# A change to a kernel

A Trainium2 kernel in raw Bass for eight cores. Each change is traced through the code before it is run; then its result is given, and at the end why.

## The inputs

From the reference program:

~~~python
D_MODEL = 1024
BATCH = 8
SEQ = 2048
DEPTH = 1
MLA_HEADS = 8
MLA_NOPE = 64
MLA_ROPE = 32
MLA_V = 64
Q_LORA = 384
KV_LORA = 256
ROPE_THETA = 10000.0
SWA_HEADS = 8
SWA_KV_HEADS = 2
SWA_HEAD_DIM = 64
WINDOW = 128
Q_BLOCK = 128
D_FF = 4 * D_MODEL
EPS = 1e-6
MIX_WIDTH = MLA_HEADS * MLA_V + SWA_HEADS * SWA_HEAD_DIM
SWA_Q_COLS = SWA_HEADS * SWA_HEAD_DIM
SWA_KV_COLS = SWA_KV_HEADS * SWA_HEAD_DIM
IN_COLS = Q_LORA + KV_LORA + MLA_ROPE + SWA_Q_COLS + 2 * SWA_KV_COLS
N_MOD = 6
kernel_name = "hybrid_mla_swa_sink_alibi_sqrelu_adaln"
def setup_inputs(seed: int = 0) -> dict:
    key = jax.random.key(seed)
    ks = jax.random.split(key, 20)
    n = jax.random.normal
    f32 = jnp.float32
    return {
        "x": n(ks[0], (BATCH, SEQ, D_MODEL), f32),
        "c": n(ks[1], (BATCH, D_MODEL), f32),
        "w_ada": n(ks[2], (DEPTH, D_MODEL, N_MOD * D_MODEL), f32) * D_MODEL ** -0.5,
        "b_ada": n(ks[3], (DEPTH, N_MOD * D_MODEL), f32) * 0.02,
        "norm_mix_g": 1.0 + 0.05 * n(ks[4], (DEPTH, D_MODEL), f32),
        "w_in": n(ks[5], (DEPTH, D_MODEL, IN_COLS), f32) * D_MODEL ** -0.5,
        "g_qa": 1.0 + 0.05 * n(ks[6], (DEPTH, Q_LORA), f32),
        "w_qb": n(ks[7], (DEPTH, Q_LORA, MLA_HEADS, MLA_NOPE + MLA_ROPE), f32) * Q_LORA ** -0.5,
        "g_kva": 1.0 + 0.05 * n(ks[8], (DEPTH, KV_LORA), f32),
        "w_kvb": n(ks[9], (DEPTH, KV_LORA, MLA_HEADS, MLA_NOPE + MLA_V), f32) * KV_LORA ** -0.5,
        "sinks": 0.5 * n(ks[10], (DEPTH, SWA_HEADS), f32),
        "w_o": n(ks[11], (DEPTH, MIX_WIDTH, D_MODEL), f32) * MIX_WIDTH ** -0.5,
        "norm_mlp_g": 1.0 + 0.05 * n(ks[12], (DEPTH, D_MODEL), f32),
        "w_up": n(ks[13], (DEPTH, D_MODEL, D_FF), f32) * D_MODEL ** -0.5,
        "w_down": n(ks[14], (DEPTH, D_FF, D_MODEL), f32) * D_FF ** -0.5,
        "final_g": 1.0 + 0.05 * n(ks[15], (D_MODEL,), f32),
    }
~~~

## The kernel

This version passes the check below. Parts that the changes do not touch are left out, as marked.

~~~python
import numpy as np
import concourse.bass as bass
import concourse.mybir as mybir
from concourse.bass_utils import run_bass_kernel_spmd
from contextlib import ExitStack
F32 = mybir.dt.float32
BF16 = mybir.dt.bfloat16
ALU = mybir.AluOpType
AF = mybir.ActivationFunctionType
T = 2048
D = 1024
NT = 16
KC = 8
NG = 4
EPS = 1e-6
NEG = -1.0e6
PH_ALL = "sa012x3yce"
def _sz(dt):
    return 2 if dt == BF16 else 4
class Alloc:
    def __init__(self, name, lo, hi, phases):
        self.name, self.lo, self.hi, self.phases = name, lo, hi, phases
        self.bufs = []
        self.overl = []
class Buf:
    __slots__ = ("name", "alloc", "w", "r", "dsem", "dcnt")
    def __init__(self, name, alloc=None):
        self.name, self.alloc = name, alloc
        self.w = None
        self.r = []
        self.dsem = None
        self.dcnt = 0
        if alloc is not None:
            alloc.bufs.append(self)
class Op:
    __slots__ = ("eng", "fn", "deps", "sig", "cnt", "dma", "dbuf", "dval")
    def __init__(self, eng, fn):
        self.eng, self.fn = eng, fn
        self.deps = []
        self.sig = False
        self.cnt = 0
        self.dma = False
        self.dbuf = None
        self.dval = 0
class Sched:
    ENGS = ["pe", "act", "dve", "pool", "sp"]
    def __init__(self):
        self.ops = {e: [] for e in self.ENGS}
        self.final = []
    def _add_dep(self, op, d, kind):
        if d is None or d is op:
            return
        if (not d.dma) and d.eng == op.eng:
            if op.eng == "pe" or op.eng == "sp":
                return
        op.deps.append((d, d.dbuf.dcnt if d.dma else 0))
# ... lines 57 to 74 left out
    def op(self, eng, fn, r=(), w=()):
        o = Op(eng, fn)
        self._collect(o, r, w)
        self.ops[eng].append(o)
        return o
    def dma(self, q, fn, key, r=(), w=()):
        o = Op(q, fn)
        o.dma = True
        o.dbuf = key
        self._collect(o, r, w)
        key.dcnt += 16
        o.dval = key.dcnt
        self.ops[q].append(o)
        return o
    def emit(self, nc, es, block, handles):
        sem_budget = [0]
        def newsem(name):
            sem_budget[0] += 1
            return es.enter_context(nc.semaphore(name))
# ... lines 94 to 114 left out
        def run(e, h):
            seen = {}
            for o in self.ops[e]:
                need = {}
                for (d, dv) in o.deps:
                    if d.dma:
                        k, v = d.dbuf.dsem, dv
                    else:
                        k, v = esem[d.eng], d.cnt
                    kk = k.num
                    if seen.get(kk, 0) >= v:
                        continue
                    if kk not in need or need[kk][1] < v:
                        need[kk] = (k, v)
                for kk, (k, v) in need.items():
                    h.wait_ge(k, v)
                    seen[kk] = v
                ins = o.fn(h)
                if o.dma:
                    ins.then_inc(o.dbuf.dsem, 16)
                elif o.sig:
                    ins.then_inc(esem[e], 1)
            if e == "sp":
                fin = {}
                for o in self.final:
                    kk = o.dbuf.dsem.num
                    if kk not in fin or fin[kk][1] < o.dval:
                        fin[kk] = (o.dbuf.dsem, o.dval)
                for kk, (k, v) in fin.items():
                    h.wait_ge(k, v)
        @block.tensor
        def _(h):
            run("pe", h)
        @block.scalar
        def _(h):
            run("act", h)
        @block.vector
        def _(h):
            run("dve", h)
        @block.gpsimd
        def _(h):
            run("pool", h)
        @block.sync
        def _(h):
            run("sp", h)
class Arena:
    def __init__(self, nbytes, plan):
        self.nbytes, self.plan = nbytes, plan
        self.allocs = []
        self.t = None
    def alloc(self, name, nbytes, phases):
        nbytes = (nbytes + 63) // 64 * 64
        lo = self.plan[name] if self.plan is not None else 0
        a = Alloc(name, lo, lo + nbytes, phases)
        if self.plan is not None:
            for o in self.allocs:
                if o.lo < a.hi and a.lo < o.hi:
                    assert not set(o.phases) & set(a.phases), (o.name, a.name)
                    o.overl.append(a)
                    a.overl.append(o)
        self.allocs.append(a)
        return a
    def ap(self, a, shape, dtype, byte_off=0, p0=0):
# ... lines 178 to 184 left out
        if dtype != BF16:
            v = v.bitcast(dtype)
        if len(shape) == 3:
            v = v.rearrange("p (a b) -> p a b", a=shape[1], b=shape[2])
        elif len(shape) == 4:
            v = v.rearrange("p (a b c) -> p a b c", a=shape[1], b=shape[2], c=shape[3])
        return v
def place(asked, nbytes):
    rnd = np.random.RandomState(1)
    for attempt in range(6000):
        amp = 0.5 + 2.0 * (attempt % 4)
        keys = [(a.phases == PH_ALL, (a.hi - a.lo) * (len(a.phases) if attempt % 3 == 2 else 1) * (1.0 + amp * rnd.rand())) for a in asked]
        cut = rnd.randint(2, len(PH_ALL))
        done, plan = [], {}
        for i in sorted(range(len(asked)), key=lambda i: keys[i], reverse=True):
            a = asked[i]
            size = a.hi - a.lo
            busy = sorted((l, h) for l, h, ph in done if ph & set(a.phases))
            if attempt % 2 and PH_ALL.index(a.phases[0]) >= cut:
                lo = nbytes - size
                for l, h in sorted(busy, key=lambda b: -b[1]):
# ... lines 206 to 219 left out
            plan[a.name] = lo
        if len(plan) == len(asked):
            return plan
    raise RuntimeError("no placement found")
SBUF_BYTES = 207 * 1024
def build_program(plan=None):
    nc = bass.Bass("TRN2", target_bir_lowering=False)
    S = Sched()
    AR = Arena(SBUF_BYTES, plan)
    def din(name, shape, dt=F32):
        return nc.dram_tensor(name, list(shape), dt, kind="ExternalInput").ap()
    xt_d = din("xt", [NG * 128, KC * 512])
    cols_d = din("cols", [128, 96])
    wada_d = din("wada", [24 * 128, 2048])
# ... lines 234 to 244 left out
    out_d = nc.dram_tensor("out", [NG * 128, KC * 512], F32, kind="ExternalOutput").ap()
    es = ExitStack()
    with es:
        AR.t = es.enter_context(nc.sbuf_tensor("arena", [128, AR.nbytes // 2], BF16))
        PS = es.enter_context(nc.psum_tensor("ps", [128, 8, 512], F32))
        bankb = [Buf(f"bank{i}") for i in range(8)]
        def bk(i, rows=None, cols=None):
            r0, r1 = rows if rows else (0, 128)
            c0, c1 = cols if cols else (0, 512)
            return PS[r0:r1, i, c0:c1]
        def region(name, shape, dtype, phases):
            free = 1
            for s in shape[1:]:
                free *= s
            a = AR.alloc(name, free * _sz(dtype), phases)
            return a, AR.ap(a, shape, dtype)
        def tile1(name, shape, dtype, phases):
            a, v = region(name, shape, dtype, phases)
            return v, Buf(name, a)
        IDENTB, bIDENT = tile1("identb", [128, 128], BF16, PH_ALL)
        ONESB, bONES = tile1("onesb", [128, 128], BF16, PH_ALL)
        EPSC, bEPS = tile1("epsc", [128, 1], F32, PH_ALL)
        a_MOD, MODCOL = region("modcol", [128, 48], F32, PH_ALL)
        bMOD = [Buf(f"mod{j}", a_MOD) for j in range(24)]
        COLS, bCOLS = tile1("cols", [128, 96], F32, PH_ALL)
        CCOL, BADA, GQKV, SINK = COLS[:, 0:8], COLS[:, 8:56], COLS[:, 80:85], COLS[:, 88:96]
        GCOLS = COLS[:, 56:80].rearrange("p (a b) -> p a b", a=3, b=8)
        GC1, bGC1 = tile1("gc1", [128, 8], F32, PH_ALL)
        GC2, bGC2 = tile1("gc2", [128, 8], F32, PH_ALL)
        SILU, bSILU = tile1("silu", [128, 8], BF16, PH_ALL)
        SHC, bSHC = tile1("shc", [128, 8, 2], BF16, PH_ALL)
        SHL, bSHL = tile1("shl", [128, 8], F32, PH_ALL)
        BCOL, bBCOL = tile1("bcol", [128, 16], F32, PH_ALL)
        BTMP, bBTMP = tile1("btmp", [128, 16, 2], F32, PH_ALL)
        SK8, bSK8 = tile1("sk8", [128, 8], F32, PH_ALL)
        H2T, bH2 = [], []
        WUP, bWUP, WDN, bWDN = [], [], [], []
        def mlp_weights(pu, pd):
            i = len(WUP)
            v, b = tile1(f"WUP{i}", [128, 8, 1024], BF16, pu)
            WUP.append(v)
            bWUP.append(b)
            v, b = tile1(f"WDN{i}", [128, 8, 1024], BF16, pd)
            WDN.append(v)
            bWDN.append(b)
        mlp_weights("ce", "ce")
        for g in range(NG):
            a, v = region(f"H2T{g}", [128, 8, 512], BF16, "ce")
            H2T.append(v)
            bH2.append([Buf(f"H2T{g}_{k}", a) for k in range(8)])
        SQ2, bSQ2 = [], []
        NSQ2 = 12
        for i in range(NSQ2):
            v, b = tile1(f"SQ2{i}", [128, 512], BF16, "3yce")
            SQ2.append(v)
            bSQ2.append(b)
        ACC2, bACC2 = tile1("ACC2", [128, 512], F32, "e")
        RX2, bRX2 = tile1("RX2", [128, 512], F32, "ce")
        TMP, bTMP = [], []
        for i in range(2):
            v, b = tile1(f"TMP{i}", [128, 512], F32, "ce")
            TMP.append(v)
            bTMP.append(b)
        MIXT, bMIXT = [], []
        for g in range(NG):
            a, v = region(f"MIXT{g}", [128, 8, 512], BF16, "012x3yc"[(0, 1, 2, 4)[g]:])
            MIXT.append(v)
            bMIXT.append([Buf(f"MIXT{g}_{c}", a) for c in range(4)] + [[Buf(f"MIXT{g}_s{n}", a) for n in range(4)]])
        X1T, bX1, bX1D = [], [], []
        for g in range(NG):
            a, v = region(f"X1T{g}", [128, 8, 512], F32, ("3yce", "yce", "ce", "ce")[g])
            X1T.append(v)
            bX1.append([Buf(f"X1T{g}_{k}", a) for k in range(8)])
            bX1D.append(Buf(f"X1D{g}", a))
        WO, bWO = tile1("WO", [128, 8, D], BF16, "3yc")
        mlp_weights("e", "e")
        UT, bUT = [], []
        for i in range(2):
            a, v = region(f"UT{i}", [128, 8, 512], BF16, "e")
            UT.append(v)
            bUT.append([Buf(f"UT{i}_{f}", a) for f in range(8)])
        K_, bK, V_E0, bV, bVones = [], [], [], [], []
        for g in range(NG):
            ph = ("a012x3y", "012x3y", "12x3y", "x3y")[g]
            a, v = region(f"K{g}", [128, 8, 512], BF16, ph)
            K_.append(v)
            bK.append([[Buf(f"K{g}_{h}n", a), Buf(f"K{g}_{h}p", a)] for h in range(8)])
# ... lines 332 to 335 left out
        a_SWK, SWK = region("SWK", [128, T], BF16, "a012x3y")
        bSWK = [Buf(f"SWK{g}", a_SWK) for g in range(NG)]
        a_SWV = AR.alloc("SWV", 16 * 192 * 2, "sa012x3y")
        bSWV = [Buf(f"SWV{t}", a_SWV) for t in range(NT)]
# ... lines 340 to 359 left out
        NQ = 12
# ... lines 361 to 379 left out
        NSQ = 6
# ... lines 381 to 396 left out
        TK = [LATF[:, i, :] for i in range(2)]
# ... lines 398 to 418 left out
        PSTR = AR.nbytes // 2
        arena_handle = AR.t
        def rap(off, dims, parts=128):
            return bass.AP(tensor=arena_handle, offset=off, ap=[[PSTR, parts]] + [list(d) for d in dims])
        def v_tile_out(t):
            return rap(V_E0[t // 4] + (t % 4) * 768, [[192, 4], [128, 2], [1, 64]])
        def vaug(t, h):
            return rap(V_E0[t // 4] + (t % 4) * 768 + (h // 2) * 192 + (0 if h % 2 == 0 else 64), [[1, 128]])
        def swv_tile_out(t):
            return rap(SWV_E0 + t * 192, [[128, 2], [1, 64]])
        def swvaug(t, kv):
            return rap(SWV_E0 + t * 192 + (0 if kv == 0 else 64), [[1, 128]])
        def bcast_row(d_ap, n):
            return bass.AP(tensor=d_ap.tensor, offset=d_ap.offset, ap=[[0, 128], [1, n]])
        def mm(bank, rows, cols, lhsT, rhs, start, stop, r):
            S.op("pe", lambda h: h.matmul(bk(bank, rows, cols), lhsT=lhsT, rhs=rhs, start=start, stop=stop),
                 r=r, w=[bankb[bank]])
        def rstd_rows(bank, dst, bdst, nf):
            S.op("act", lambda h: h.activation(out=dst, in_=bk(bank), func=AF.Ln, scale=1.0 / nf, bias=EPSC),
                 r=[bankb[bank], bEPS], w=[bdst])
            S.op("act", lambda h: h.activation(out=dst, in_=dst, func=AF.Exp, scale=-0.5), r=[bdst], w=[bdst])
        def copy_on(eng, out, in_, r, w):
            if eng == "act":
                S.op("act", lambda h: h.activation(out=out, in_=in_, func=AF.Copy), r=r, w=w)
            else:
                S.op(eng, lambda h: h.tensor_copy(out=out, in_=in_), r=r, w=w)
        def ada_dma(n2, slot):
            S.dma("pool", lambda h: h.dma_start(out=WAD[slot].rearrange("p a b -> p (a b)"),
                                                in_=wada_d[n2 * 128:(n2 + 1) * 128, :]), bWAD[slot], w=[bWAD[slot]])
        def ada_items(n2, slot, bank, nxt=None):
            items = []
            for half in range(2):
                def go(half=half):
                    for k in range(8):
                        mm(bank, None, (half, half + 1), WAD[slot][:, k, half * 128:(half + 1) * 128], SILU[:, k:k + 1],
                           k == 0, k == 7, [bSILU, bWAD[slot]])
                    if half == 1:
                        S.op("dve", lambda h: h.tensor_tensor(out=MODCOL[:, 2 * n2:2 * n2 + 2], in0=bk(bank, None, (0, 2)),
                                                              in1=BADA[:, 2 * n2:2 * n2 + 2], op=ALU.add),
                             r=[bankb[bank], bCOLS], w=[bMOD[n2]])
                        if nxt is not None:
                            ada_dma(nxt, slot)
                items.append(go)
            return items
        sq_ctr = [0]
        def x_dma(G, after=()):
            for i in range(2):
                S.dma("sp", lambda h, i=i: h.dma_start(
                    out=XT[:, 4 * i:4 * i + 4, :].rearrange("p a b -> p (a b)"),
                    in_=xt_d[G * 128:(G + 1) * 128, i * 2048:(i + 1) * 2048]), bXD[i], r=list(after),
                      w=[bXD[i]] + bXT[4 * i:4 * i + 4])
        def x_square(k):
            S.op("act", lambda h: h.activation(out=SQX[k], in_=XT[:, k, :], func=AF.Square),
                 r=[bXD[k // 4], bXT[k]], w=[bSQX[k]])
        def x_sum(k, bank):
            mm(bank, None, None, ONESB, SQX[k], k == 0, k == 7, [bONES, bSQX[k]])
            if k == 7:
                rstd_rows(bank, RX, bRX, D)
        def x_scale(k):
            S.op("dve", lambda h: h.scalar_tensor_tensor(out=HT[:, k, :], in0=XT[:, k, :], scalar=GC1[:, k:k + 1],
                                                         in1=RX, op0=ALU.mult, op1=ALU.mult),
                 r=[bXD[k // 4], bXT[k], bRX, bGC1], w=[bHT[k]])
        class Rot:
            def __init__(self, banks):
                self.banks, self.i = banks, 0
            def next(self):
                b = self.banks[self.i % len(self.banks)]
                self.i += 1
                return b
        hold = [None]
        def group(rot, rows, cols, pairs, after):
            st = {}
            items = []
            n = len(pairs)
            for i, (l, rr_, bufs) in enumerate(pairs):
                def go(i=i, l=l, rr_=rr_, bufs=bufs):
                    if i == 0:
                        st["b"] = rot.next()
                    mm(st["b"], rows, cols, l, rr_, i == 0, i == n - 1, bufs)
                    if i == n - 1:
                        if hold[0] is None:
                            after(st["b"])
                        else:
                            hold[0].append(lambda: after(st["b"]))
                items.append(go)
            return items
        def proj(rot, blk, after):
            return group(rot, None, None, [(WIN[blk][:, k, :], HT[:, k, :], [bWIN[blk], bHT[k]]) for k in range(8)], after)
        def it(fs, cost=1.0, tag=None):
            return [(cost, f, tag if i == len(fs) - 1 else None) for i, f in enumerate(fs)]
        def swa_streams(G, rot):
            def plus(eng, out, in_, m, r, w):
                if eng == "act":
                    S.op("act", lambda h: h.activation(out=out, in_=in_, func=AF.Identity, bias=BCOL[:, m:m + 1]), r=r + [bBCOL], w=w)
                else:
                    S.op("dve", lambda h: h.tensor_scalar(out=out, in0=in_, scalar1=BCOL[:, m:m + 1], scalar2=None, op0=ALU.add),
                         r=r + [bBCOL], w=w)
            def swk_after(b):
                plus("act" if G == 0 else "dve", SWK[:, G * 512:(G + 1) * 512], bk(b), 5, [bankb[b]], [bSWK[G]])
            def swq_after(c4):
                def f(b):
                    plus("act" if c4 % 2 == 0 or G == 0 else "dve", SWQ[:, :, c4, :],
                         bk(b).rearrange("p (a b) -> p a b", a=4, b=128), 6 + c4, [bankb[b]], [bSWQ[c4]])
                return f
            def swv_after(t):
                def f(b):
                    S.op("dve", lambda h: h.tensor_tensor(
                        out=swv_tile_out(t), in0=bk(b, None, (0, 128)).rearrange("p (a b) -> p a b", a=2, b=64),
                        in1=BIASV.rearrange("p (a b) -> p a b", a=2, b=64), op=ALU.add), r=[bankb[b], bBIASV], w=[bSWV[t]])
                return f
# ... lines 529 to 537 left out
        def ada_stream(n2, rot):
            nxt = n2 + 2 if n2 + 2 < 24 else None
            st = {}
            def half(i):
                if i == 0:
                    st["it"] = ada_items(n2, n2 % 2, rot.next(), nxt)
                st["it"][i]()
            return [(2.5, lambda: half(0), None), (2.5, lambda: half(1), None)]
        def pool_sum(acc, bacc, sqs, bsqs, i, n):
            if i == 0:
                return
            first = (sqs[0], [bsqs[0]]) if i == 1 else (acc, [bacc])
            out = (sqs[1], [bsqs[1]]) if i == n - 1 else (acc, [bacc])
            S.op("pool", lambda h: h.tensor_tensor(out=out[0], in0=first[0], in1=sqs[1], op=ALU.add),
                 r=first[1] + [bsqs[1]], w=out[1])
        square_items = [(2.0, lambda k=k: x_square(k), None) for k in range(8)]
        def x_sum_stream(rot):
            st = {}
            def go(k):
                if k == 0:
                    st["b"] = rot.next()
                x_sum(k, st["b"])
            return it([lambda k=k: go(k) for k in range(8)])
        def csx_load(G):
            S.dma("sp", lambda h: h.dma_start(out=CSX, in_=csx_d[:, G * 512:(G + 1) * 512]), bCSX, w=[bCSX])
# ... lines 563 to 565 left out
                def f(b):
                    s = sq_ctr[0] % NSQ
                    sq_ctr[0] += 1
                    lat[m] = s
                    if m < 2:
                        S.op("act", lambda h: h.activation(out=LATF[:, m, :], in_=bk(b), func=AF.Identity, bias=BCOL[:, m:m + 1]),
                             r=[bankb[b], bBCOL], w=[bLF[m]])
                    else:
                        S.op("act", lambda h: h.activation(out=QRAW[:, m - 2, :], in_=bk(b), func=AF.Identity,
                                                           scale=GQKV[:, m - 2:m - 1], bias=BCOL[:, 10 + m:11 + m]),
                             r=[bankb[b], bCOLS, bBCOL], w=[bQR[m - 2]])
                    S.op("act", lambda h: h.activation(out=SQ[s], in_=bk(b), func=AF.Square, bias=BCOL[:, m:m + 1]),
                         r=[bankb[b], bBCOL], w=[bSQ[s]])
# ... lines 579 to 583 left out
                    def go(j=j, m=m):
                        if j == 0:
                            st["b"] = rot.next()
                        mm(st["b"], None, None, ONESB, SQ[lat[m]], j == 0, j == len(ms) - 1, [bONES, bSQ[lat[m]]])
                        if j == len(ms) - 1:
                            rstd_rows(st["b"], RR[i], bRR[i], nf)
                            then()
                    out.append(go)
                return out
            def kv_norm():
                for m in range(2):
                    S.op("dve", lambda h, m=m: h.scalar_tensor_tensor(out=KVN[:, m, :], in0=LATF[:, m, :], scalar=GQKV[:, 3 + m:4 + m],
                                                                      in1=RR[0], op0=ALU.mult, op1=ALU.mult),
                         r=[bLF[m], bRR[0], bCOLS], w=[bKN[m]])
            def q_norm():
                S.op("dve", lambda h: h.tensor_tensor(out=CSX, in0=CSX, in1=RR[1], op=ALU.mult),
                     r=[bCSX, bRR[1]], w=[bCSX])
            def rope_after(b):
                for i in range(2):
                    r0 = 64 + 32 * i
                    S.op("dve", lambda h, i=i, r0=r0: h.scalar_tensor_tensor(
                        out=TK[i][64:96, :], in0=bk(b, (r0, r0 + 32)), scalar=BCOL[r0:r0 + 32, 10:11], in1=CSX[r0:r0 + 32, :],
                        op0=ALU.add, op1=ALU.mult), r=[bankb[b], bCSX, bBCOL], w=[bTK[i]])
            def rope_add():
                for i in range(2):
                    r0 = 64 + 32 * i
                    S.op("dve", lambda h, r0=r0: h.tensor_tensor(out=KPE[r0:r0 + 32, :], in0=TK[0][64:96, :],
                                                                in1=TK[1][64:96, :], op=ALU.add),
                         r=bTK, w=[bKPE])
            def rope_copy(h0):
                for hh in range(h0, h0 + 4):
                    S.op("dve", lambda h, hh=hh: h.tensor_copy(out=K_[G][64:128, hh, :], in_=KPE[64:128, :]),
                         r=[bKPE], w=[bK[G][hh][1]])
            def k_after(hp):
                def f(b):
                    for half in range(2):
                        hh = 2 * hp + half
                        copy_on("dve" if half and G > 0 else "act", K_[G][0:64, hh, :], bk(b, (half * 64, half * 64 + 64)),
                                [bankb[b]], [bK[G][hh][0]])
                return f
            def v_after(t):
                def f(b):
                    copy_on("dve", v_tile_out(t), bk(b).rearrange("p (a b c) -> p a b c", a=4, b=2, c=64),
                            [bankb[b]], [bV[G][t % 4]])
                return f
            def q_after(hh):
                qs = (G * 8 + hh) % NQ
                def f(b):
                    S.op("dve", lambda h: h.tensor_tensor(out=QG[qs], in0=bk(b), in1=CSX, op=ALU.mult),
                         r=[bankb[b], bCSX], w=[bQG[qs]])
                return f
            def v_ones():
                S.op("pool", lambda h: h.memset(rap(V_E0[G] + 64, [[192, 16], [1, 64]]), 1.0), w=[bVones[G]])
# ... lines 637 to 649 left out
        def run_items(items):
            for _, f, _ in items:
                f()
# ... lines 653 to 658 left out
        first = [4, 5, 6, 7, 0, 1, 2, 3]
        def win_dma(blk):
            S.dma("pool", lambda h: h.dma_start(out=WIN[blk].rearrange("p a b -> p (a b)"),
                                                in_=win_d[blk * 128:(blk + 1) * 128, :]), bWIN[blk], w=[bWIN[blk]])
# ... lines 663 to 740 left out
        def bias_v(bank):
            for k in range(8):
                for i in range(2):
                    mm(bank, None, (0, 128), SHB[:, i, k, :], WIN[10][:, k, :], k == 0 and i == 0, k == 7 and i == 1,
                       [bSHB, bWIN[10]])
            S.op("dve", lambda h: h.tensor_copy(out=BIASV, in_=bk(bank, None, (0, 128))), r=[bankb[bank]], w=[bBIASV])
# ... lines 747 to 755 left out
        MLA_SCALE = float(96 ** -0.5)
        SWA_SCALE = 0.125
        SPAIRS = [(0, 1), (2, 3)]
        OBANKS = [4, 5]
        LAG = 2
# ... lines 761 to 820 left out
        def emit_exp(u):
# ... lines 822 to 830 left out
            if i1 - i0 == 2:
                S.op("act", lambda h: h.activation(out=PT[p][:, :, c0:c1], in_=PS[:, b0:b0 + 2, c0:c1], func=AF.Exp, scale=sc),
                     r=[bankb[b0], bankb[b0 + 1]], w=[bPT[p]])
            else:
                S.op("act", lambda h: h.activation(out=PT[p][:, i0, c0:c1], in_=bk(b0 + i0, None, (c0, c1)), func=AF.Exp, scale=sc),
                     r=[bankb[b0 + i0]], w=[bPT[p]])
        def norm_pair(nl, out_ap, in_num, in_ld, w):
            S.op("act", lambda h: h.activation(out=LD[nl], in_=LD[nl], func=AF.Exp, scale=-1.0), r=bLD[nl], w=bLD[nl])
            S.op("pool", lambda h: h.tensor_tensor(out=out_ap, in0=in_num, in1=in_ld, op=ALU.mult),
                 r=bNUM[nl] + bLD[nl], w=w)
        def emit_pv(u):
            p, ob = u.pt, u.ob
            if u.kind == "mla":
                for i, (j, idx, c0, c1, q0) in enumerate(u.pv):
                    S.op("pe", lambda h, j=j, idx=idx, c0=c0, c1=c1, q0=q0, st=u.first and i == 0,
                         sp_=u.last and i == len(u.pv) - 1: h.matmul(
                             bk(ob, None, (q0, q0 + c1 - c0)), lhsT=vaug(j, u.h), rhs=PT[p][:, idx, c0:c1], start=st, stop=sp_,
                             skip_group_check=True),
                         r=[bV[j // 4][j % 4], bVones[j // 4], bPT[p]], w=[bankb[ob]])
                if not u.last:
                    return
                odd = u.h % 2
# ... lines 853 to 859 left out
                def later():
                    S.op("act", lambda h: h.activation(out=LD[nl][u_lo[0]:u_lo[1], :], in_=bk(ob, u_dn), func=AF.Ln),
                         r=[bankb[ob]], w=[bLD[nl][odd]])
                    if odd:
                        hp = u.h // 2
                        norm_pair(nl, MIXT[u.G][:, hp, :], NUM[nl], LD[nl], [bMIXT[u.G][hp]])
                deferred.append(later)
            else:
                n, kv = u.n, u.kv
                idxs = (0, 1) if n > 0 else (1,)
                for ii, idx in enumerate(idxs):
                    tkt = n - 1 + idx
                    mm(ob, None, None, swvaug(tkt, kv), PT[p][:, idx, :], ii == 0, ii == len(idxs) - 1,
                       [bSWV[tkt], bSWVones, bPT[p]])
                if kv == 0:
# ... lines 875 to 882 left out
                def later():
                    S.op("act", lambda h: h.activation(out=LD[nl], in_=LD[nl], func=AF.Ln), r=bLD[nl], w=bLD[nl])
                    q4 = lambda v: v.rearrange("p (g q) -> p g q", g=4, q=128)
                    norm_pair(nl, MIXT[u.G][:, 4:8, (n % 4) * 128:(n % 4 + 1) * 128], q4(NUM[nl]), q4(LD[nl]),
                              [bMIXT[u.G][4][n % 4]])
                if kv:
                    deferred.append(later)
        def load_up(q):
            s_ = q % 2
            for i in range(2):
                S.dma("pool", lambda h, i=i: h.dma_start(
                    out=WUP[s_][:, 4 * i:4 * i + 4, :].rearrange("p a b -> p (a b)"),
                    in_=wup_d[q * 128:(q + 1) * 128, i * 4096:(i + 1) * 4096]), bWUP[s_], w=[bWUP[s_]] if i == 0 else [])
        def load_down(q):
            s_ = q % 2
            for i in range(2):
                S.dma("pool", lambda h, i=i: h.dma_start(
                    out=WDN[s_][:, 4 * i:4 * i + 4, :].rearrange("p a b -> p (a b)"),
                    in_=wdn_d[q * 128:(q + 1) * 128, i * 4096:(i + 1) * 4096]), bWDN[s_], w=[bWDN[s_]] if i == 0 else [])
        def load_pass(q):
            load_up(q)
            load_down(q)
# ... lines 905 to 907 left out
        def run_deferred():
            while deferred:
                deferred.pop(0)()
        done = set()
        budget = [0.0]
        def pop():
            c, f, tag = filler.pop(0)
            f()
            if tag:
                done.add(tag)
            return c
        def fill(c):
            budget[0] += c
            while filler and budget[0] >= filler[0][0]:
                budget[0] -= pop()
        def need(tag):
            while tag not in done:
                pop()
                budget[0] = 0.0
        def push_unit(u, c):
            emit_scores(u)
            emit_exp(u)
            run_deferred()
            fill(c / 2)
            pending.append(u)
            if len(pending) > LAG:
                emit_pv(pending.pop(0))
            fill(c / 2)
# ... lines 936 to 938 left out
        def x1_dma(G):
            S.dma("sp", lambda h: h.dma_start(out=X1T[G].rearrange("p a b -> p (a b)"), in_=xt_d[G * 128:(G + 1) * 128, :]),
                  bX1D[G], w=[bX1D[G]] + bX1[G])
        def flat(ls):
            return [x for l in ls for x in l]
        def spread(pe, side):
            out, n, m, d = [], len(pe), len(side), 0
            for i, x in enumerate(pe):
                out.append(x)
                while d < m and (d + 1) * n <= (i + 1) * m:
                    out.append(side[d])
                    d += 1
            return out + side[d:]
        scale_items = [(3.5, lambda k=k: x_scale(k), None) for k in range(8)]
        done |= {("qp", 0, 0), ("qp", 0, 1)} | {("qp", g, h_) for g in range(1, NG) for h_ in range(8)}
        sq2 = {}
        sq2_ctr = [0]
        def square_of(G, k, eng="act", tree=False):
            s = sq2_ctr[0] % NSQ2
            sq2_ctr[0] += 1
            sq2[(G, k)] = s
            if eng == "act":
                S.op("act", lambda h: h.activation(out=SQ2[s], in_=X1T[G][:, k, :], func=AF.Square), r=[bX1[G][k]], w=[bSQ2[s]])
            else:
                S.op("pool", lambda h: h.tensor_tensor(out=SQ2[s], in0=X1T[G][:, k, :], in1=X1T[G][:, k, :], op=ALU.mult),
                     r=[bX1[G][k]], w=[bSQ2[s]])
            if tree:
                s0 = sq2[(G, max(k - 1, 0))]
                pool_sum(ACC2, bACC2, [SQ2[s0], SQ2[s]], [bSQ2[s0], bSQ2[s]], k, 8)
        def wo_items(G, rot, eng):
            mix = [([bMIXT[G][c]] if c < 4 else bMIXT[G][4]) for c in range(8)]
            items = []
            for fb in range(8):
                def after(b, fb=fb):
                    S.op("dve", lambda h: h.scalar_tensor_tensor(
                        out=X1T[G][:, fb, :], in0=bk(b), scalar=MODCOL[:, 16 + fb:17 + fb], in1=X1T[G][:, fb, :],
                        op0=ALU.mult, op1=ALU.add), r=[bankb[b], bMOD[8 + fb // 2], bX1D[G], bX1[G][fb]], w=[bX1[G][fb]])
                    square_of(G, fb, eng)
                items += it(group(rot, None, None, [(WO[:, c, fb * 128:(fb + 1) * 128], MIXT[G][:, c, :], mix[c] + [bWO])
                                                    for c in range(8)], after))
            return items
        def c_wo(G, between=None):
            for i, (_, f, _) in enumerate(wo_items(G, rotC, "act")):
                if i == 24 and between:
                    between()
                f()
        def adas(a, b):
            return [ada_stream(n2, rotB) for n2 in range(a, b)]
        for G in range(NG):
            swap = [(0.0, lambda G=G: csx_load(G + 1), None)]
            xnext = [(0.0, lambda G=G: x_dma(G + 2), None)] if G + 2 < NG else []
            scales = [[x] for x in scale_items]
            if G == 0:
                bq = [(5.0, lambda: bias_cols([6, 7, 8, 9], rotB.next()), None)]
                bv = [(5.0, lambda: bias_v(rotB.next()), None)]
                groups = [qp[2], qp[3], bq, swq_[0], swq_[1]]
                groups += spread([swq_[2], swq_[3], bv, swv_[0], qp[4]], [[x] for x in square_items])
                groups += [x_sum_stream(rotB), flat(swv_[1:])] + spread(qp[5:], scales) + [swap, xnext]
            else:
                k_, q_, v_ = swa_streams(G, rotB)
                groups = [swap] + [k_] + q_ + v_
                if G + 1 < NG:
                    groups += spread([[]] * 3, scales) + [xnext]
            if G + 1 < NG:
                lats, kvstat, kr, rope, qstat, kp, vp, qp = a_streams(G + 1, rotB)
                body = lats + [kvstat, kr, qstat] + rope
                if G == 2:
                    filler += flat(spread(groups + body, adas(20, 24)) + kp + vp + qp)
                else:
                    body = spread(body[3:], [[x] for x in square_items])
                    later = lats[:3] + body + kp + vp + qp[:5] + [x_sum_stream(rotB)] + qp[5:]
                    if G == 0:
# ... lines 1011 to 1013 left out
            else:
                filler += flat(groups[1:])
                S.dma("pool", lambda h: h.dma_start(out=WO.rearrange("p a b -> p (a b)"), in_=wo_d), bWO, w=[bWO])
                x1_dma(0)
                filler.append((0.0, lambda: x1_dma(1), None))
                filler += wo_items(0, rotB, "pool")
            order = []
            for hp in range(4):
                for hh in (2 * hp, 2 * hp + 1):
                    order += mla_units(G, hh)
                ns = [hp] if G + 1 < NG else [[], [0], [1], [2, 3]][hp]
                for n_ in ns:
                    for kv in range(2):
                        u = Unit()
                        u.kind, u.G, u.n, u.kv = "swa", G, 4 * G + n_, kv
                        u.ob = OBANKS[ctr["ob"] % 2]
                        ctr["ob"] += 1
                        order.append(u)
            left = len(order)
            for u in order:
                need(("swa", u.n) if u.kind == "swa" else ("qp", G, u.h))
                push_unit(u, sum(c for c, _, _ in filler) / left)
                left -= 1
            while filler:
                pop()
        while pending:
            emit_pv(pending.pop(0))
            run_deferred()
        S.op("dve", lambda h: h.scalar_tensor_tensor(out=GC2, in0=MODCOL[:, 32:40], scalar=1.0, in1=GCOLS[:, 1, :],
                                                     op0=ALU.add, op1=ALU.mult), r=bMOD[16:20] + [bCOLS], w=[bGC2])
        for g in range(2, NG):
            x1_dma(g)
        load_pass(0)
        rotC = Rot([0, 1, 2, 3])
        rotS = Rot([4, 5])
        def sums(G, tree=False):
            b = rotS.next()
            for k in ((7,) if tree else range(8)):
                s = sq2[(G, k)]
                mm(b, None, None, ONESB, SQ2[s], tree or k == 0, k == 7, [bONES, bSQ2[s]])
            rstd_rows(b, RX2, bRX2, D)
        tmp_ctr = [0]
        def c_norm(G):
            sums(G)
            for k in range(8):
                t_ = tmp_ctr[0] % 2
                tmp_ctr[0] += 1
                S.op("dve", lambda h, k=k, t_=t_: h.scalar_tensor_tensor(
                    out=TMP[t_], in0=X1T[G][:, k, :], scalar=GC2[:, k:k + 1], in1=RX2, op0=ALU.mult, op1=ALU.mult),
                     r=[bX1[G][k], bGC2, bRX2], w=[bTMP[t_]])
                S.op("act", lambda h, k=k, t_=t_: h.activation(out=H2T[G][:, k, :], in_=TMP[t_], func=AF.Identity,
                                                              bias=MODCOL[:, 24 + k:25 + k]),
                     r=[bTMP[t_], bMOD[12 + k // 2]], w=[bH2[G][k]])
        rotU = Rot([0, 1, 2, 3])
        rotD = Rot([4, 5, 6, 7])
        rt_ctr = [0]
        def mlp_up(q, G):
            s_, us = q % 2, (q * 4 + G) % 2
            for fc in range(8):
                b = rotU.next()
                for k in range(8):
                    mm(b, None, None, WUP[s_][:, k, fc * 128:(fc + 1) * 128], H2T[G][:, k, :], k == 0, k == 7,
                       [bWUP[s_], bH2[G][k]])
                rs = rt_ctr[0] % 2
                rt_ctr[0] += 1
                S.op("act", lambda h, b=b, rs=rs: h.activation(out=TMP[rs], in_=bk(b), func=AF.Relu), r=[bankb[b]], w=[bTMP[rs]])
                S.op("act", lambda h, rs=rs, fc=fc: h.activation(out=UT[us][:, fc, :], in_=TMP[rs], func=AF.Square),
                     r=[bTMP[rs]], w=[bUT[us][fc]])
        def mlp_down(q, G, between=None):
            s_, us = q % 2, (q * 4 + G) % 2
            for fb in range(8):
                if fb == 3 and between:
                    between()
                b = rotD.next()
                for fc in range(8):
                    mm(b, None, None, WDN[s_][:, fc, fb * 128:(fb + 1) * 128], UT[us][:, fc, :], fc == 0, fc == 7,
                       [bWDN[s_], bUT[us][fc]])
                S.op("dve", lambda h, b=b, fb=fb: h.scalar_tensor_tensor(
                    out=X1T[G][:, fb, :], in0=bk(b), scalar=MODCOL[:, 40 + fb:41 + fb], in1=X1T[G][:, fb, :],
                    op0=ALU.mult, op1=ALU.add), r=[bankb[b], bMOD[20 + fb // 2], bX1[G][fb]], w=[bX1[G][fb]])
                if q == 3:
                    square_of(G, fb, tree=G < NG - 1)
        def final(G):
            sums(G, G < NG - 1)
            for k in range(8):
                S.op("dve", lambda h, k=k: h.scalar_tensor_tensor(out=X1T[G][:, k, :], in0=X1T[G][:, k, :],
                                                                  scalar=GCOLS[:, 2, k:k + 1], in1=RX2, op0=ALU.mult, op1=ALU.mult),
                     r=[bX1[G][k], bCOLS, bRX2], w=[bX1[G][k]])
                if k % 2:
                    od = S.dma("sp", lambda h, k=k: h.dma_start(
                        out=out_d[G * 128:(G + 1) * 128, (k - 1) * 512:(k + 1) * 512],
                        in_=X1T[G][:, k - 1:k + 1, :].rearrange("p a b -> p (a b)")), bX1[G][k], r=[bX1[G][k - 1], bX1[G][k]])
                    S.final.append(od)
        for G in range(1, NG):
            c_wo(G, lambda G=G: c_norm(G - 1))
        load_pass(1)
        mlp_up(0, 0)
        c_norm(NG - 1)
        seq = [(q, G) for q in range(4) for G in range(NG)]
        for i, (q, G) in enumerate(seq):
            if i + 1 < len(seq):
                mlp_up(*seq[i + 1])
            mlp_down(q, G, (lambda G=G: final(G - 1)) if q == 3 and G > 0 else None)
            if G == NG - 1 and q + 2 < 4:
                load_pass(q + 2)
        final(NG - 1)
        block = es.enter_context(nc.Block())
        S.emit(nc, es, block, None)
    return nc
def _host_consts():
    identf = np.eye(128, dtype=np.float32)
    i = np.arange(32)
    freqs = 10000.0 ** (-(i % 16).astype(np.float64) / 16.0)
    ang = freqs[:, None] * np.arange(T, dtype=np.float64)[None, :]
    sgn = np.where(i < 16, -1.0, 1.0)[:, None]
    csx = np.concatenate([np.ones((64, T)), np.cos(ang), np.sin(ang) * sgn], axis=0).astype(np.float32)
    tk = np.arange(128)[:, None]
    tq = np.arange(128)[None, :]
    tri = np.where(tk <= tq, 0.0, NEG)
    tri = np.concatenate([tri, tri], axis=1).astype(np.float32)
    smask = np.zeros((128, 2, 2, 4, 128), dtype=np.float32)
    for kv in range(2):
        for g in range(4):
            h = kv * 4 + g
            slope = 2.0 ** (-(h + 1))
            d_own = (tq - tk).astype(np.float64)
            d_prev = (128 + tq - tk).astype(np.float64)
            smask[:, 1, kv, g, :] = np.where(tk <= tq, -slope * d_own * 8.0, NEG)
            smask[:, 0, kv, g, :] = np.where(tk > tq, -slope * d_prev * 8.0, NEG)
    return identf, csx, tri, smask.reshape(128, 2048)
def _tiles(w, nblk, bc):
    c = w.shape[0] // 128
    return np.ascontiguousarray(w.reshape(c, 128, nblk, bc).transpose(2, 1, 0, 3).reshape(nblk * 128, c * bc))
_NC_CACHE = {}
def kernel(x, c, w_ada, b_ada, norm_mix_g, w_in, g_qa, w_qb, g_kva, w_kvb, sinks,
# ... lines 1149 to 1174 left out
    for b in range(8):
        m = dict(shared)
        m["xt"] = np.ascontiguousarray(x[b].reshape(NG, 512, KC, 128).transpose(0, 3, 2, 1).reshape(NG * 128, KC * 512))
        cols = np.zeros((128, 96), dtype=np.float32)
        cols[:, 0:8] = c[b].reshape(8, 128).T
# ... lines 1180 to 1184 left out
        in_maps.append(m)
    if "nc" not in _NC_CACHE:
        _NC_CACHE["nc"] = build_program(place(build_program(), SBUF_BYTES))
    nc = _NC_CACHE["nc"]
    res = run_bass_kernel_spmd(nc, in_maps, core_ids=list(range(8)))
    outs = []
    for b in range(8):
        o = np.asarray(res.results[b]["out"], dtype=np.float32).reshape(NG, 128, KC, 512)
        outs.append(o.transpose(0, 3, 2, 1).reshape(T, D))
    return np.stack(outs, axis=0)
~~~

## The check

Each version is built for the chip and then run in the instruction-level simulator with its race detector on. The run must end, and the outputs must be finite and agree with the reference within bounds. A version can fail by a data race, a semaphore race, a deadlock, NaN or inf, wrong values, a read of memory that it has not written, or a refusal by the build. The simulator fills memory that was never written with NaN and refuses most reads of bytes that still belong to an earlier tile. The race detector takes semaphore waits and drains, with what follows from them, as order. Queue order serves between TensorE's matmuls and transposes, except in the row-tile case below; on another engine it does not order a compute instruction's write after an earlier compute instruction's read, whatever the distance. It also counts as data races, when nothing orders them, two engines on one PSUM bank and 32-partition quadrant, reads included; two matmuls from different row tiles of one tiling mode into one bank and quadrant; and two Pool instructions in which different Q7 cores both read or both write the same 16 partitions, the cores being counted from each operand's start partition. A wait on an engine's compute instruction covers its earlier compute instructions. Most reads of SBUF or PSUM bytes last written under another tensor's name are refused, padding included.

## Change 1, to the kernel above

~~~diff
--- before.py
+++ after.py
@@ -293,7 +293,7 @@
             H2T.append(v)
             bH2.append([Buf(f"H2T{g}_{k}", a) for k in range(8)])
         SQ2, bSQ2 = [], []
-        NSQ2 = 12
+        NSQ2 = 11
         for i in range(NSQ2):
             v, b = tile1(f"SQ2{i}", [128, 512], BF16, "3yce")
             SQ2.append(v)
@@ -301,7 +301,7 @@
         ACC2, bACC2 = tile1("ACC2", [128, 512], F32, "e")
         RX2, bRX2 = tile1("RX2", [128, 512], F32, "ce")
         TMP, bTMP = [], []
-        for i in range(2):
+        for i in range(3):
             v, b = tile1(f"TMP{i}", [128, 512], F32, "ce")
             TMP.append(v)
             bTMP.append(b)
@@ -977,10 +977,10 @@
                 items += it(group(rot, None, None, [(WO[:, c, fb * 128:(fb + 1) * 128], MIXT[G][:, c, :], mix[c] + [bWO])
                                                     for c in range(8)], after))
             return items
-        def c_wo(G, between=None):
+        def c_wo(G, between=()):
             for i, (_, f, _) in enumerate(wo_items(G, rotC, "act")):
-                if i == 24 and between:
-                    between()
+                if i % 8 == 0 and 3 <= i // 8 < 3 + len(between):
+                    between[i // 8 - 3]()
                 f()
         def adas(a, b):
             return [ada_stream(n2, rotB) for n2 in range(a, b)]
@@ -1053,17 +1053,25 @@
                 mm(b, None, None, ONESB, SQ2[s], tree or k == 0, k == 7, [bONES, bSQ2[s]])
             rstd_rows(b, RX2, bRX2, D)
         tmp_ctr = [0]
+        def in_parts(first, one, n):
+            def turn(i):
+                if i == 0:
+                    first()
+                else:
+                    for k in range((i - 1) * 8 // n, i * 8 // n):
+                        one(k)
+            return [lambda i=i: turn(i) for i in range(n + 1)]
         def c_norm(G):
-            sums(G)
-            for k in range(8):
-                t_ = tmp_ctr[0] % 2
+            def one(k):
+                t_ = tmp_ctr[0] % 3
                 tmp_ctr[0] += 1
-                S.op("dve", lambda h, k=k, t_=t_: h.scalar_tensor_tensor(
+                S.op("dve", lambda h: h.scalar_tensor_tensor(
                     out=TMP[t_], in0=X1T[G][:, k, :], scalar=GC2[:, k:k + 1], in1=RX2, op0=ALU.mult, op1=ALU.mult),
                      r=[bX1[G][k], bGC2, bRX2], w=[bTMP[t_]])
-                S.op("act", lambda h, k=k, t_=t_: h.activation(out=H2T[G][:, k, :], in_=TMP[t_], func=AF.Identity,
-                                                              bias=MODCOL[:, 24 + k:25 + k]),
+                S.op("act", lambda h: h.activation(out=H2T[G][:, k, :], in_=TMP[t_], func=AF.Identity,
+                                                   bias=MODCOL[:, 24 + k:25 + k]),
                      r=[bTMP[t_], bMOD[12 + k // 2]], w=[bH2[G][k]])
+            return in_parts(lambda: sums(G), one, 4)
         rotU = Rot([0, 1, 2, 3])
         rotD = Rot([4, 5, 6, 7])
         rt_ctr = [0]
@@ -1074,16 +1082,16 @@
                 for k in range(8):
                     mm(b, None, None, WUP[s_][:, k, fc * 128:(fc + 1) * 128], H2T[G][:, k, :], k == 0, k == 7,
                        [bWUP[s_], bH2[G][k]])
-                rs = rt_ctr[0] % 2
+                rs = rt_ctr[0] % 3
                 rt_ctr[0] += 1
                 S.op("act", lambda h, b=b, rs=rs: h.activation(out=TMP[rs], in_=bk(b), func=AF.Relu), r=[bankb[b]], w=[bTMP[rs]])
                 S.op("act", lambda h, rs=rs, fc=fc: h.activation(out=UT[us][:, fc, :], in_=TMP[rs], func=AF.Square),
                      r=[bTMP[rs]], w=[bUT[us][fc]])
-        def mlp_down(q, G, between=None):
+        def mlp_down(q, G, between=()):
             s_, us = q % 2, (q * 4 + G) % 2
             for fb in range(8):
-                if fb == 3 and between:
-                    between()
+                if 3 <= fb < 3 + len(between):
+                    between[fb - 3]()
                 b = rotD.next()
                 for fc in range(8):
                     mm(b, None, None, WDN[s_][:, fc, fb * 128:(fb + 1) * 128], UT[us][:, fc, :], fc == 0, fc == 7,
@@ -1094,29 +1102,33 @@
                 if q == 3:
                     square_of(G, fb, tree=G < NG - 1)
         def final(G):
-            sums(G, G < NG - 1)
-            for k in range(8):
-                S.op("dve", lambda h, k=k: h.scalar_tensor_tensor(out=X1T[G][:, k, :], in0=X1T[G][:, k, :],
-                                                                  scalar=GCOLS[:, 2, k:k + 1], in1=RX2, op0=ALU.mult, op1=ALU.mult),
+            last = G == NG - 1
+            def one(k):
+                S.op("pool" if last and k % 3 == 2 else "dve", lambda h: h.scalar_tensor_tensor(
+                    out=X1T[G][:, k, :], in0=X1T[G][:, k, :], scalar=GCOLS[:, 2, k:k + 1], in1=RX2, op0=ALU.mult, op1=ALU.mult),
                      r=[bX1[G][k], bCOLS, bRX2], w=[bX1[G][k]])
-                if k % 2:
-                    od = S.dma("sp", lambda h, k=k: h.dma_start(
-                        out=out_d[G * 128:(G + 1) * 128, (k - 1) * 512:(k + 1) * 512],
-                        in_=X1T[G][:, k - 1:k + 1, :].rearrange("p a b -> p (a b)")), bX1[G][k], r=[bX1[G][k - 1], bX1[G][k]])
+                k0 = k if last else k - 1
+                if last or k % 2:
+                    od = S.dma("sp", lambda h: h.dma_start(
+                        out=out_d[G * 128:(G + 1) * 128, k0 * 512:(k + 1) * 512],
+                        in_=X1T[G][:, k0:k + 1, :].rearrange("p a b -> p (a b)")), bX1[G][k], r=bX1[G][k0:k + 1])
                     S.final.append(od)
+            return in_parts(lambda: sums(G, not last), one, 4)
         for G in range(1, NG):
-            c_wo(G, lambda G=G: c_norm(G - 1))
+            c_wo(G, c_norm(G - 1))
         load_pass(1)
         mlp_up(0, 0)
-        c_norm(NG - 1)
+        for f in c_norm(NG - 1):
+            f()
         seq = [(q, G) for q in range(4) for G in range(NG)]
         for i, (q, G) in enumerate(seq):
             if i + 1 < len(seq):
                 mlp_up(*seq[i + 1])
-            mlp_down(q, G, (lambda G=G: final(G - 1)) if q == 3 and G > 0 else None)
+            mlp_down(q, G, final(G - 1) if q == 3 and G > 0 else ())
             if G == NG - 1 and q + 2 < 4:
                 load_pass(q + 2)
-        final(NG - 1)
+        for f in final(NG - 1):
+            f()
         block = es.enter_context(nc.Block())
         S.emit(nc, es, block, None)
     return nc
~~~

### Trace

1. Hunks in order.
 - `NSQ2` goes 12 to 11: one [128,512] BF16 tile fewer (phases "3yce"), and `sq2_ctr % NSQ2` changes.
 - A third `TMP` tile (F32, "ce").
 - `c_wo` takes a list and calls `between[i // 8 - 3]` at items 24, 32, 40, 48, 56.
 - New `in_parts`; `c_norm` returns five turns and uses `TMP` modulo 3.
 - `mlp_up` uses `TMP` modulo 3.
 - `mlp_down` calls one turn before each of fb 3 to 7.
 - `final` returns five turns. For G=3 every k%3==2 runs on Pool, and each k has its own DMA keyed by `bX1[3][k]`.
 - The call sites pass or run the lists.

2. Does the square ring with 11 slots lose a square before it is summed? `wo_items(0)` takes counters 0 to 7, slots 0..7. In `c_wo(1)`, fb 0, 1, 2 take counters 8, 9, 10, slots 8, 9, 10, in `after` at items 7, 15 and 23 (assuming `hold[0]` is None here; its uses are in left-out lines). At item 24, before `f()`, `between[0]` runs `sums(0)`, which reads slots 0..7. Fb 3 comes at item 31 with counter 11, slot 0, so it is recorded after the sum's read. Exactly 8+3 = 11 are live.
 Middle: `c_wo(2)` has group 1 at counters 8..15, group 2's first three at 16..18; 8..18 are eleven distinct slots. Last: `c_wo(3)` holds 16..26, again eleven. Group 3 uses counters 24..31, and nothing squares before `c_norm(3)`. The ring is just large enough.

3. The same question in the last MLP pass. `mlp_down(3,0)` takes 32..39 with `tree=True`. `square_of` reads `SQ2[s0]` of k-1 and `SQ2[s]`; at k=1 it is the pair 0 and 1, later `ACC2` plus the new one, and k=7 writes the sum into `SQ2[s]`. `sums(0, True)` reads only `sq2[(0,7)]`, counter 39, slot 6. Before it, `mlp_down(3,1)` takes 40, 41, 42: slots 7, 8, 9. Slot 6 survives. For G=3, `sums(3, False)` reads all eight of counters 56..63, and no square follows. `ACC2` restarts from two squares at i=1. This closes on the counter arithmetic.

4. Do the turns cover every k once? `in_parts` with n=4: turn 0 runs `first`; turn 1 `range(0,2)`, turn 2 `range(2,4)`, turn 3 `range(4,6)`, turn 4 `range(6,8)`. In `c_wo`, i//8 = 3..7 matches five entries, and i%8==0 precedes the group's first matmul, so no open accumulation group is cut. In `mlp_down`, `3 <= fb < 8` gives indices 0..4 before `rotD.next()`. An empty tuple gives `3 <= fb < 3`, never true.

5. Late binding: the lambdas in `one(k)` lost their default arguments and run at emit time. `k`, `t_` and `k0` are locals of one call of `one`, `G` and `last` locals of one call of `c_norm` or `final`. Each call makes a new scope, so the values stay. The turn lambdas bind `i=i`. The `between` list is built at the call, so `G` is current.

6. `RX2` is now live over a longer stretch. `sums(G-1)` writes it in turn 0; turns 1 to 4 read it. Does another `rstd_rows` into `RX2` fall in between? The next `sums` is the next `c_wo` or `mlp_down`, or the list run after all five turns. `wo_items` and `mlp_down` write no `RX2`. The value holds.
 The reads are recorded by `r=[..., bRX2]`, so the next writer depends on them, as far as `_collect` (left out) does what its arguments imply.

7. PSUM: `rotS` alternates banks 4 and 5. In `mlp_down(3,G)`, `rotD` also uses 4..7. `sums` is at the same place as before and its group is contiguous, `bankb[b]` in `w`. Every reader of the bank carries `bankb[b]` too. In phase c, `rotC` uses 0..3 and no bank is shared.

8. `TMP[2]`: who writes it before its first read? In `c_norm(0)`, k=2 gives t_=2, the DVE instruction writes it with `w=[bTMP[t_]]`, then ACT reads it. In `mlp_up`, `rs=2` is written by Relu then read by Square. `rt_ctr` and `tmp_ctr` are independent, but both go through `bTMP`, so reuse is ordered by buffer. The loop appends three items, and its `v, b` are `TMP2`.

9. H2T order: `mlp_up(0,0)` reads `H2T[0]`, finished in `c_wo(1)`. `mlp_up(0,3)` comes after the loop running `c_norm(3)`. All eight k of each group are written before their read. Dependencies point only to ops already appended, so no cycle among queues arises.

10. Space, per partition. Fixed tiles: 256+256+64+192+384+64+64+64+64+64+64+128+64 = 1728. Phase e: WUP and WDN 65536, H2T 32768, SQ2 11264, ACC2 2048, RX2 2048, TMP 6144, X1T 65536, UT 16384, together 203456 with the fixed ones. The limit is 211968. Phase c: 1728 + 32768 + 32768 + 11264 + 2048 + 6144 + 32768 + 65536 + 16384 = 201408. Further tiles in left-out lines cannot be added. Phases 3 and y shrink by 1024, c grows by 1024 and e too. `place` tries 6000 random orders, so the fit is likely but not shown; its inner lines are left out.

11. The Pool instruction: `scalar_tensor_tensor` on `h` of gpsimd for k=2 and 5. Operands: X1T F32 SBUF, `GCOLS[:, 2, k:k+1]` F32 [128,1] SBUF, `RX2` F32 SBUF; output SBUF. No PSUM, so the rule against GpSimd in PSUM is kept. Whether this form exists for Pool the Trainium skill does not say; it says GpSimd runs ordinary elementwise work more slowly. The operation is mult and mult in fp32, so values match DVE's to rounding. This remains the chief doubt.

12. Ordering around it. X1T[3][2] was last written by DVE in `mlp_down(3,3)` and read by ACT's square; Pool's `r` and `w` both hold `bX1[3][2]`, and `_add_dep` appends for other engines. The two Pool instructions start at partition 0, so core k meets only its own 16 partitions; no cross-core pair arises. Each element k is a disjoint slice, and DVE writes other k.

13. The store: for `last`, `k0 = k`, slice `[:, k:k+1, :]` flattens to 512, and the target is columns `k*512:(k+1)*512`. `r=bX1[3][k:k+1]` is a one-item list, so the DMA waits for its writer, Pool included. For others k odd, `k0=k-1`, and both elements come in the same turn. The keys `bX1[3][k]` rise from four to eight, four more semaphores at most; printed keys are far below 256. Every key carries one store, and `S.final` holds all.

14. Weighing. The riskiest new access is the eleven-slot ring at `sums(G-1)`; `between[0]` at item 24, before fb 3's square, closes it. Remaining doubts are Pool's acceptance of the three-operand form and the unseen packing. Neither is shown to fail, so the forecast is a pass.

Verdict before the run: it passes the check (chance of passing: 83 in 100).

### Result

The version was refused by the build.

~~~text
ValueError: I-8398: Engine Pool is invalid for TensorScalarPtr instruction. Must be DVE. A scalar_tensor_tensor runs only on the Vector engine (DVE), and the compiler refuses the program. Use nc.vector.scalar_tensor_tensor
  line 154, in emit: @block.gpsimd
  line 156, in _: run("pool", h)
  line 132, in run: ins = o.fn(h)
  line 1107, in <lambda>: S.op("pool" if last and k % 3 == 2 else "dve", lambda h: h.scalar_tensor_tensor(
~~~

## Trying a fix

Step 11 left this open as its chief doubt. The message settles it: `scalar_tensor_tensor` lowers to TensorScalarPtr, which Pool cannot run, so line 1107 fails for k = 2 and 5. ScalarE can apply the `GCOLS` gain; Pool then multiplies by `RX2` with `tensor_tensor`, keeping its share.

~~~diff
--- before.py
+++ after.py
@@ -1105,7 +1105,14 @@
             last = G == NG - 1
             def one(k):
-                S.op("pool" if last and k % 3 == 2 else "dve", lambda h: h.scalar_tensor_tensor(
-                    out=X1T[G][:, k, :], in0=X1T[G][:, k, :], scalar=GCOLS[:, 2, k:k + 1], in1=RX2, op0=ALU.mult, op1=ALU.mult),
-                     r=[bX1[G][k], bCOLS, bRX2], w=[bX1[G][k]])
+                if last and k % 3 == 2:
+                    S.op("act", lambda h: h.activation(out=X1T[G][:, k, :], in_=X1T[G][:, k, :], func=AF.Identity,
+                                                       scale=GCOLS[:, 2, k:k + 1]),
+                         r=[bX1[G][k], bCOLS], w=[bX1[G][k]])
+                    S.op("pool", lambda h: h.tensor_tensor(out=X1T[G][:, k, :], in0=X1T[G][:, k, :], in1=RX2, op=ALU.mult),
+                         r=[bX1[G][k], bRX2], w=[bX1[G][k]])
+                else:
+                    S.op("dve", lambda h: h.scalar_tensor_tensor(
+                        out=X1T[G][:, k, :], in0=X1T[G][:, k, :], scalar=GCOLS[:, 2, k:k + 1], in1=RX2, op0=ALU.mult, op1=ALU.mult),
+                         r=[bX1[G][k], bCOLS, bRX2], w=[bX1[G][k]])
                 k0 = k if last else k - 1
                 if last or k % 2:
~~~

Pool already runs `tensor_tensor` here, and ScalarE already takes a column as `scale` with Identity. `bX1[3][k]` orders the old readers, ScalarE, Pool and the store in turn; the product changes only in rounding. No tile is added. The refusal came while emitting, possibly in the unplaced first build, so the packing with the third `TMP` tile may still be untested. That is the main remaining risk; a pass is expected. Chance of passing: 90 in 100.

The patched version passed the check.

The patch cures the fault: the build accepts the program, and the check confirms order and values for ScalarE and Pool together; the patched version was not run on a chip. Change 1 stays. The gain now waits in `final`, though it could follow `square_of`. The forecast that packing "may still be untested" is likely wrong: `place` needs the list from `build_program()`, so a left-out line likely returns it before `emit`.

## Why change 1 failed

The rule comes from the build's message: `scalar_tensor_tensor` runs only on the Vector engine, whatever its operands. `S.op` merely records a lambda, so the refusal waits until `ins = o.fn(h)` calls the builder with the Pool handle; the first such call ends the build. Before change 1, `final` sent this form to `"dve"` for each k, and that choice protected it.

On a chip. The build refuses this version, so no program exists and nothing reaches a chip.

The trace in hindsight. Step 11 found the instruction and checked memories and dtypes, but left its acceptance by Pool open, and step 14 counted that as a doubt and forecast a pass. The printed kernel gave a strong hint: every printed `scalar_tensor_tensor` in it is on `"dve"`, while Pool's printed compute ops are `memset` and `tensor_tensor`, and `square_of` switches to `tensor_tensor` for Pool. The rule itself comes from the message.

Step 10's totals 203456 and 201408 recount as printed, and so does "Phases 3 and y shrink by 1024, c grows by 1024": SQ2 loses 1024 bytes and TMP gains 2048. The ring arithmetic of steps 2 and 3 holds, and the patched version passed with `NSQ2 = 11` and the third `TMP` tile, which also settles the packing. In step 7, "no bank is shared" is right for `rotC` against `rotS`.

To carry over. When a change moves an instruction to another engine, check that this engine accepts that instruction form, apart from operands and ordering; `scalar_tensor_tensor` belongs to the Vector engine only, while Pool takes a plain `tensor_tensor`.
